# A change to a kernel

A Trainium2 kernel in Tile. Each change is traced through the code before it is run; then its result is given, and at the end why.

## The inputs

From the reference program:

~~~python
D_MODEL = 1024
BATCH = 1
SEQ = 512
DEPTH = 2
N_A_LAYERS = DEPTH // 2
N_B_LAYERS = DEPTH - N_A_LAYERS
SSM_GROUP = 16
SSM_GROUPS = D_MODEL // SSM_GROUP
SSM_STATE = 64
DT_MIN = 1e-3
DT_MAX = 1e-1
HEAD_DIM = 64
N_HEADS = D_MODEL // HEAD_DIM
DILATED_BRANCHES = ((128, 1), (512, 4), (2048, 16))
N_BRANCHES = len(DILATED_BRANCHES)
BRANCH_WIDTH = N_HEADS * HEAD_DIM
Q_WIDTH = N_BRANCHES * BRANCH_WIDTH
D_FF = 4 * D_MODEL
BLOCK = 128
EPS = 1e-6
NEG = -1e30
kernel_name = "yoco_s5_dilated_attn_hybrid"
_drawn_inputs = setup_inputs
def setup_inputs(seed: int = 0) -> dict:
    key = jax.random.key(seed)
    ks = jax.random.split(key, 24)
    f32 = jnp.float32
    def nrm(k, shape, std):
        return jax.random.normal(k, shape, f32) * std
    n_idx = jnp.arange(SSM_STATE, dtype=f32)
    gp = (N_A_LAYERS, SSM_GROUPS, SSM_STATE)
    return {
        "x": nrm(ks[0], (BATCH, SEQ, D_MODEL), 1.0),
        "c": nrm(ks[1], (BATCH, D_MODEL), 1.0),
        "ln_g": 1.0 + nrm(ks[2], (DEPTH, 2, D_MODEL), 0.02),
        "ada_w": nrm(ks[3], (DEPTH, 2, D_MODEL, 3 * D_MODEL), 0.5 * D_MODEL ** -0.5),
        "ada_b": nrm(ks[4], (DEPTH, 2, 3 * D_MODEL), 0.02),
        "ssm_lam_re": -0.5 + nrm(ks[5], gp, 0.01),
        "ssm_lam_im": math.pi * n_idx + nrm(ks[6], gp, 0.01),
        "ssm_log_dt": jax.random.uniform(ks[7], (N_A_LAYERS, SSM_GROUPS), f32, math.log(DT_MIN), math.log(DT_MAX)),
        "ssm_b_re": nrm(ks[8], gp + (SSM_GROUP,), (2 * SSM_GROUP) ** -0.5),
        "ssm_b_im": nrm(ks[9], gp + (SSM_GROUP,), (2 * SSM_GROUP) ** -0.5),
        "ssm_c_re": nrm(ks[10], (N_A_LAYERS, SSM_GROUPS, SSM_GROUP, SSM_STATE), 0.5),
        "ssm_c_im": nrm(ks[11], (N_A_LAYERS, SSM_GROUPS, SSM_GROUP, SSM_STATE), 0.5),
        "ssm_d": nrm(ks[12], (N_A_LAYERS, D_MODEL), 1.0),
        "ssm_w_glu": nrm(ks[13], (N_A_LAYERS, D_MODEL, 2 * D_MODEL), D_MODEL ** -0.5),
        "kv_g": 1.0 + nrm(ks[14], (D_MODEL,), 0.02),
        "kv_ada_w": nrm(ks[15], (D_MODEL, 2 * D_MODEL), 0.5 * D_MODEL ** -0.5),
        "kv_ada_b": nrm(ks[16], (2 * D_MODEL,), 0.02),
        "w_kv": nrm(ks[17], (D_MODEL, 2 * Q_WIDTH), D_MODEL ** -0.5),
        "attn_w_q": nrm(ks[18], (N_B_LAYERS, D_MODEL, Q_WIDTH), D_MODEL ** -0.5),
        "attn_w_o": nrm(ks[19], (N_B_LAYERS, BRANCH_WIDTH, D_MODEL), BRANCH_WIDTH ** -0.5),
        "mlp_w1": nrm(ks[20], (DEPTH, D_MODEL, D_FF), D_MODEL ** -0.5),
        "mlp_w2": nrm(ks[21], (DEPTH, D_FF, D_MODEL), D_FF ** -0.5),
        "final_g": 1.0 + nrm(ks[22], (D_MODEL,), 0.02),
    }
def setup_inputs(seed=0):
    import zlib
    import numpy as np
    out = dict(_drawn_inputs(seed))
    spreads = {}
    factors = {'ln_g': 4.254, 'ssm_lam_re': 8.0, 'kv_g': 8.0, 'kv_ada_b': 8.0, 'final_g': 2.835}
    for name, (base, spread) in spreads.items():
        noise = np.random.default_rng([zlib.crc32(name.encode()), seed]).standard_normal(out[name].shape)
        drawn = base * np.exp(spread * noise) if base else spread * noise
        out[name] = __import__('jax').numpy.asarray(drawn.astype(out[name].dtype))
    for name, factor in factors.items():
        out[name] = (out[name] * factor).astype(out[name].dtype)
    return out
~~~

## The kernel

This version passes the check below. Parts that the changes do not touch are left out, as marked.

~~~python
import math
from contextlib import ExitStack, contextmanager
import concourse.bass as bass
import concourse.tile as tile
from concourse import mybir
from concourse._compat import with_exitstack
F32 = mybir.dt.float32
F32R = mybir.dt.float32r
AF = mybir.ActivationFunctionType
ALU = mybir.AluOpType
P = 128
D = 1024
KT = D // P
T = 512
FF = 4 * D
L = 8
NC = T // L
GI = 32
EPS = 1e-6
MAGIC = 1.5 * 2.0 ** 23
TWO_PI_1 = 6.28125
TWO_PI_2 = 0.0019350051879882812
TWO_PI_3 = 2.0 * math.pi - TWO_PI_1 - TWO_PI_2
NEG = -1e30
C_ID = 0
C_ONE = 128
C_SWAP = 256
C_DK = 384
C_SG = 416
C_REP = 418
C_MSK = 546
C_BLK = 562
C_MOD = 566
C_N = 598
HALF = [slice(0, T // 2), slice(T // 2, T)]
M_W = [64 * (qb + 1) + (256 if qb else 128) for qb in range(4)]
# ... lines 37 to 69 left out
class Trunk:
    def __init__(self, ctx, tc, a, out):
        self.tc, self.nc, self.a, self.out = tc, tc.nc, a, out
        self.dbg = {}
        self.sb = ctx.enter_context(tc.tile_pool(name="sb", bufs=1))
        self.ps = ctx.enter_context(tc.tile_pool(name="ps", bufs=1, space=bass.MemoryType.PSUM))
        self.dram = ctx.enter_context(tc.tile_pool(name="dr", bufs=1, space=bass.MemoryType.DRAM))
        self.n = 0
    def t(self, shape, tag, bufs=1, dt=F32):
        self.n += 1
        return self.sb.tile(shape, dt, name=f"{tag}_{self.n}", tag=tag, bufs=bufs)
    def w(self, shape, dt=F32):
        return self.t(shape, "W", 13, dt)
    def hid(self, shape, dt=F32):
        return self.t(shape, "hid", 4, dt)
    def mm_ps(self):
        self.n += 1
        return self.ps.tile([P, 512], F32, name=f"mm{self.n}", tag="mm", bufs=4)
    def aux_ps(self):
        self.n += 1
        return self.ps.tile([P, 512], F32, name=f"aux{self.n}", tag="aux", bufs=4)
# ... lines 91 to 127 left out
    def vectors(self):
        nc = self.nc
        self.vec = {}
        for gi, (grp, n, nat) in enumerate(self.vec_rows):
            pt = self.aux_ps()
            nc.tensor.transpose(pt[:, 0:n], nat, self.ident[0:n, 0:n])
            col = self.t([P, n], f"vcol{gi}")
            nc.scalar.copy(col, pt[:, 0:n])
            o = 0
            for name, _, m in grp:
                self.vec[name] = col[:, o:o + m]
                o += m
    def load_x(self):
        nc, a = self.nc, self.a
        xn = [self.hid([P, 4, 512]) for _ in range(2)]
        xv = a["x"][0].rearrange("(c i l) (s f) -> i s c l f", i=2, l=4, s=2)
        for i in range(2):
            for s in range(2):
                nc.sync.dma_start(xn[i][s * 64:(s + 1) * 64], xv[i, s])
        self.x_nat = xn
        self.h = [self.t([P, T], f"h{k}") for k in range(KT)]
    def norm_x(self):
        nc = self.nc
        xn = self.x_nat
        ss = self.t([P, L], "ss")
        junk = self.t([P, 512], "sqs")
        for l in range(L):
            nc.scalar.activation(junk, xn[l // 4][:, l % 4], AF.Square, accum_out=ss[:, l:l + 1])
        pt = self.aux_ps()
        nc.tensor.matmul(pt[:, 0:L], self.swap, ss, start=True, stop=True)
        self.rs = self.t([P, L], "rs")
        nc.scalar.activation(self.rs, pt[:, 0:L], AF.Sqrt, bias=self.eps, scale=1.0 / D)
        self.xg = [self.w([P, 16, L, 16]) for _ in range(2)]
    def scale_x(self, hf):
        for l in range(L):
            self.nc.scalar.activation(self.xg[hf][:, :, l], self.x_nat[l // 4][:, l % 4, hf * 256:(hf + 1) * 256]
                                      .rearrange("p (g c) -> p g c", c=16), AF.Identity, scale=self.rs[:, l:l + 1])
    def transpose_x(self, fts):
        nc = self.nc
        for ft in fts:
            for hb in range(2):
                pt = self.mm_ps().rearrange("p (r s c) -> p r s c", r=4, s=2)
                for r in range(4):
                    nc.tensor.transpose(pt[:, r], self.x_nat[hb][:, r, ft * P:(ft + 1) * P], self.ident)
                for s in range(2):
                    hv = self.h[ft + 4 * s].rearrange("p (c l) -> p l c", l=L)
                    nc.scalar.copy(hv[:, hb * 4:hb * 4 + 4], pt[:, :, s, :])
    def skip(self):
        nc = self.nc
        pt = self.aux_ps()
        nc.tensor.transpose(pt[0:32, 0:64], self.dn.rearrange("g e c -> g (e c)"), self.ident[0:64, 0:64])
        self.dT = self.t([32, 64], "dT")
        nc.scalar.copy(self.dT, pt[0:32, 0:64])
# ... lines 181 to 193 left out
    def ada_load(self, fts):
# ... lines 195 to 208 left out
        return tiles
    def ada_dot(self, pa, tiles, ks):
        nc = self.nc
        n = tiles[0].shape[-1]
        for k in ks:
            for j in range(4):
                nc.tensor.matmul(pa[j * 32:(j + 1) * 32, 0:n], self.cb[:, k], tiles[k][:, j // 2, j % 2],
                                 start=(k == 0), stop=(k == KT - 1), tile_position=(0, j * 32))
# ... lines 217 to 240 left out
        def finish():
            nc.vector.tensor_copy(m.rearrange("p i f s g -> p (i f s g)"), pm[:, 0:ng * 6])
            nc.vector.scalar_tensor_tensor(m[:, 1], m[:, 1], 1.0, m[:, 2], ALU.add, ALU.mult)
        return finish
    def ssm_in_tr(self, ft):
        nc = self.nc
        self.unit[ft] = self.unit[ft] or {}
        self.unit[ft]["ups"] = []
        xg = self.xg[ft // 2]
        for hb in range(2):
            pt = self.mm_ps().rearrange("p (g x) -> p g x", g=4)
            for j in range(4):
                g = ft % 2 * 8 + hb * 4 + j
                nc.tensor.transpose(pt[:, j], xg[:, g].rearrange("p l c -> p (l c)"), self.ident)
            self.unit[ft]["ups"].append(pt)
    def ssm_in(self, ft):
        nc = self.nc
        u = self.unit[ft]
        ut = u["uu"][:, 0]
        for hb, pt in enumerate(u["ups"]):
            sh, g = [self.mod[ft][:, i, :, hb * 4:hb * 4 + 4].rearrange("p s g -> p g s")
                     .unsqueeze(3).broadcast_to([P, 4, 2, NC]) for i in range(2)]
            uv = ut[:, hb * 4:hb * 4 + 4].rearrange("p g (s c) -> p g s c", s=2)
            nc.vector.tensor_tensor(uv, pt.rearrange("p g (s c) -> p g s c", s=2), g, ALU.mult)
            nc.vector.tensor_tensor(uv, uv, sh, ALU.add)
    def cmul(self, eng, outr, outi, ar, ai, br, bi, t1, t2):
        eng.tensor_tensor(outr, ar, br, ALU.mult)
        eng.tensor_tensor(t1, ai, bi, ALU.mult)
        eng.tensor_tensor(outi, ar, bi, ALU.mult)
        eng.tensor_tensor(t2, ai, br, ALU.mult)
        eng.tensor_tensor(outr, outr, t1, ALU.subtract)
        eng.tensor_tensor(outi, outi, t2, ALU.add)
    def pinned(self, *only):
        @contextmanager
        def cm():
            start = len(self.nc.cur_bb.bb.instructions)
            yield
            last = {}
            nc = self.nc
            engines = [e.engine for e in only or (nc.tensor, nc.scalar, nc.vector, nc.gpsimd)]
            for i in self.nc.cur_bb.bb.instructions[start:]:
                if i.engine not in engines:
                    continue
                if i.engine in last:
                    self.after(i, last[i.engine])
                last[i.engine] = i
        return cm()
    def ssm_params(self):
        nc, a = self.nc, self.a
        v = nc.vector
        G = 64
# ... lines 292 to 320 left out
        def two(y):
            return y.unsqueeze(1).broadcast_to([G, 2, G])
# ... lines 323 to 355 left out
        for vw, o, sgn in ((bn.rearrange("g i (n c) -> g c (i n)", c=16), bc[0], ((1, 1), (-1, 1))),
                           (cn.rearrange("g c i n -> g c (i n)"), bc[1], ((1, -1), (1, 1)))):
            for hb in range(2):
# ... lines 359 to 362 left out
                for j in range(2):
# ... lines 364 to 367 left out
                    for i in range(2):
                        od, pd = ov[i * 64:i * 64 + 64], pv[(i ^ j) * 64:(i ^ j) * 64 + 64]
                        if sgn[j][i] == 1:
                            nc.scalar.copy(od, pd)
                        else:
                            nc.scalar.mul(od, pd, -1.0)
        self.dn = dn
        self.q, self.qx = q, qx
    def ssm_powers(self):
# ... lines 377 to 379 left out
        G = 64
# ... lines 381 to 393 left out
        for s in range(2):
            rows = slice(s * 64, s * 64 + 64)
            v.tensor_copy(rq[rows], pt[rows, 2:5, s * GI:(s + 1) * GI])
        self.r8 = rq[:, 2]
# ... lines 398 to 400 left out
        while n < 8:
            br = pwr[:, n - 1:n].broadcast_to([P, n, G])
            bi = pwi[:, n - 1:n].broadcast_to([P, n, G])
            lo, hi = slice(8 - 2 * n, 8 - n), slice(8 - n, 8)
            self.cmul(pool, pcr[:, lo], pci[:, lo], pcr[:, hi], pci[:, hi], br, bi, t3[:, 0:n], t4[:, 0:n])
            m = min(n, 7 - n)
# ... lines 407 to 422 left out
        def grow(n, o, m):
            br = er[:, :, n:n + 1].broadcast_to([P, GI, m])
            bi = ei[:, :, n:n + 1].broadcast_to([P, GI, m])
            a, b = slice(o, o + m), slice(n + o, n + o + m)
            self.cmul(v, er[:, :, b], ei[:, :, b], er[:, :, a], ei[:, :, a], br, bi, ew[:, 0, :, 0:m], ew[:, 1, :, 0:m])
        for n in (1, 2, 4, 8):
# ... lines 429 to 433 left out
    def pw4(self, i, ft, s, n):
        g = s * GI + ft * 8
        return self.pw[i][:, 0:n, g:g + 8].rearrange("p l g -> p g l").unsqueeze(3).broadcast_to([P, 8, n, 16])
    def ch4(self, x, i, ft, s, n):
        g = s * GI + ft * 8
        return x[:, i, g:g + 8].unsqueeze(2).broadcast_to([P, 8, n, 16])
    def ssm_p_tiles(self, ft):
        u = self.unit[ft] = self.unit[ft] or {}
        u["pp"] = self.w([P, 16, 8, 16])
        u["pT"] = self.w([P, 16, P])
        u["zs"] = self.w([P, 4, 8, NC])
        u["uu"] = (self.w if ft < 2 else self.hid)([P, 2, 8, P])
    def ssm_p(self, ft, s, eng):
        u = self.unit[ft]
        pp = u["pp"][:, s * 8:s * 8 + 8]
        tp = u["zs"][:, 2 * s:2 * s + 2].rearrange("p i g c -> p (i g c)").rearrange("p (g l c) -> p g l c", g=8, c=16)
        eng.tensor_tensor(pp, self.pw4(2, ft, s, 8), self.ch4(self.bT, 0, ft, s, 8), ALU.mult)
        eng.tensor_tensor(tp, self.pw4(3, ft, s, 8), self.ch4(self.bT, 1, ft, s, 8), ALU.mult)
        eng.tensor_tensor(pp, pp, tp, ALU.add)
    def ssm_p_tr(self, ft, s):
        nc = self.nc
        u = self.unit[ft]
        for hb in (2 * s, 2 * s + 1):
            pt = self.aux_ps().rearrange("p (g x) -> p g x", g=4)
            for j in range(4):
                nc.tensor.transpose(pt[:, j], u["pp"][:, hb * 4 + j].rearrange("p l c -> p (l c)"), self.ident)
            nc.scalar.copy(u["pT"][:, hb * 4:hb * 4 + 4], pt)
    def ssm_q(self, ft, eng):
        nc = self.nc
# ... lines 463 to 466 left out
        for s in range(2):
            g = s * GI + ft * 8
            g8 = slice(s * 8, s * 8 + 8)
            b8 = bz[:, 0:512].rearrange("p (g x) -> p g x", x=32)[:, g8, 16:32]
            tb = fl[:, 896:1024].rearrange("p (g c) -> p g c", c=16)
            c0 = [self.pw[4 + i][:, g:g + 8].unsqueeze(2).broadcast_to([P, 8, 16]) for i in range(2)]
            eng.tensor_tensor(b8, c0[0], self.bT[:, 0, g:g + 8], ALU.mult)
            eng.tensor_tensor(tb, c0[1], self.bT[:, 1, g:g + 8], ALU.mult)
            eng.tensor_tensor(b8, b8, tb, ALU.add)
            nc.scalar.copy(q[:, g8, 0], self.cT[:, 0, g:g + 8])
            qs = q[:, g8, 1:8]
            tq = fl[:, 0:896].rearrange("p (g l c) -> p g l c", g=8, c=16)
            eng.tensor_tensor(qs, self.pw4(0, ft, s, 7), self.ch4(self.cT, 0, ft, s, 7), ALU.mult)
            eng.tensor_tensor(tq, self.pw4(1, ft, s, 7), self.ch4(self.cT, 1, ft, s, 7), ALU.mult)
            eng.tensor_tensor(qs, qs, tq, ALU.subtract)
        dk = u["dk"] = self.t([32, 16, 32], "rstd", 2)
        for s in range(2):
# ... lines 484 to 486 left out
    def ssm_k(self, ft):
# ... lines 488 to 491 left out
        for j in range(4):
            for i in range(3):
                for q_ in range(4):
                    g = j * 4 + q_
                    o = pk[q_ * 32:(q_ + 1) * 32, j]
                    if i == 0:
                        nc.tensor.matmul(o, bz[:, 32 * g + 16:32 * g + 48], q[:, g, 0:8].rearrange("p l c -> p (l c)"),
                                         start=True, stop=False)
                    elif i == 1:
                        nc.tensor.matmul(o[:, 16:], bz[:, 32 * g:32 * g + 32], q[:, g, 0:7].rearrange("p l c -> p (l c)"),
                                         start=False, stop=False)
                    else:
                        nc.tensor.matmul(o[:, 0:32], self.ident[0:32, 0:32], dk[:, g],
                                         start=False, stop=True, tile_position=(0, q_ * 32))
        u["pk"] = pk
    def ssm_k_copy(self, ft):
        nc = self.nc
        u = self.unit[ft]
        pk = u["pk"]
        mt = u["mt"] = self.mt[ft % 2]
        for a_ in range(4):
            z0 = 2 * a_ * 16
            ar = slice(a_ * 32, (a_ + 1) * 32)
            for q_ in range(4):
                nc.scalar.copy(mt[ar, q_, :, z0:], pk[q_ * 32:(q_ + 1) * 32, :, 0:P - z0])
    def ssm_d(self, ft):
        nc = self.nc
        u = self.unit[ft]
        ut, pT = u["uu"][:, 0], u["pT"]
        rt = u["rt"] = self.t([P, 8, NC], "sqs")
        nc.scalar.copy(rt[:, :, 1:], self.r8[:, ft * 8:ft * 8 + 8].unsqueeze(2).broadcast_to([P, 8, NC - 1]))
        nc.vector.memset(rt[:, :, 0], 0.0)
        pd = u["d"] = []
        for i in range(2):
            d = self.mm_ps().rearrange("p (g c) -> p g c", g=8)
            for gi in range(8):
                for s in range(2):
                    nc.tensor.matmul(d[s * 64:(s + 1) * 64, gi], pT[:, s * 8 + gi, i * 64:(i + 1) * 64],
                                     ut[:, gi, s * 64:(s + 1) * 64], start=True, stop=True)
            pd.append(d)
    def ssm_scan(self, ft, eng):
        nc = self.nc
        v = nc.vector
        u = self.unit[ft]
        gs = slice(ft * 8, ft * 8 + 8)
        er, ei = [x[:, gs] for x in self.rot]
        rt = u["rt"]
# ... lines 539 to 546 left out
        v.tensor_tensor(zr, zr, tm, ALU.add)
        v.tensor_tensor(zi, tn, zi, ALU.subtract)
        fl = "p g c -> p (g c)"
        for z, w in ((zr, wr), (zi, wi)):
            v.tensor_tensor_scan(w.rearrange(fl), rt.rearrange(fl), z.rearrange(fl), 0.0, ALU.mult, ALU.add)
        S = u["S"] = u["zs"][:, 0:2].rearrange("p i g c -> p (i g c)").rearrange("p (g s c) -> p g s c", s=2, c=NC)
        v.memset(S[:, :, :, 0], 0.0)
        n = NC - 1
        wr, wi, er, ei = [x[:, :, 0:n] for x in (wr, wi, er, ei)]
        for i, (a1, b1, op) in enumerate(((er, ei, ALU.subtract), (ei, er, ALU.add))):
            ta = self.t([P, 8, NC], "sg", 2)[:, :, 0:n]
            tb = self.t([P, 8, NC], "sg", 2)[:, :, 0:n]
            eng.tensor_tensor(ta, wr, a1, ALU.mult)
            eng.tensor_tensor(tb, wi, b1, ALU.mult)
            for s in range(2):
                rows = slice(s * 64, s * 64 + 64)
                v.tensor_tensor(S[i * 64:i * 64 + 64, :, s, 1:], ta[rows], tb[rows], op)
    def ssm_out(self, ft):
# ... lines 565 to 568 left out
        for hb in range(2):
            py = self.aux_ps().rearrange("p (g x) -> p g x", g=4)
            for jj in range(4):
                gi = hb * 4 + jj
                for s in range(2):
                    g = s * 8 + gi
                    nc.tensor.matmul(py[s * 64:(s + 1) * 64, jj], ut[:, gi, s * 64:(s + 1) * 64],
                                     mt[:, g % 4, g // 4], start=True, stop=False)
                for s in range(2):
                    g = s * 8 + gi
                    nc.tensor.matmul(py[s * 64:(s + 1) * 64, jj], S[:, gi, s],
                                     q[:, g].rearrange("p l c -> p (l c)"), start=False, stop=True)
            nc.scalar.copy(y[:, :, hb * 4:hb * 4 + 4], py.rearrange("p g (l c) -> p l g c", l=L))
        u["y"] = y
    def ssm_out_tr(self, ft):
# ... lines 584 to 594 left out
        for s in range(2):
            nc.scalar.copy(uz[:, 2 * s], z[s])
            self.z[ft + 4 * s] = (uz[:, 2 * s], uz[:, 2 * s + 1])
        def finish():
            for s in range(2):
                nc.vector.tensor_tensor(uz[:, 2 * s + 1], z[s], uz[:, 2 * s].bitcast(F32), ALU.subtract)
        return finish
    def next_weights(self, depth=3):
        while self.stream and len(self.ready) <= depth:
            self.ready.append(self.weights(self.stream.pop(0)))
        return self.ready.pop(0)
    def weight_stream(self):
        a = self.a
        w = a["ssm_w_glu"][0]
        s = [[w[:, ob * P:(ob + 1) * P], w[:, D + ob * P:D + (ob + 1) * P]] for ob in range(KT)]
        for layer in range(2):
            w1, w2 = a["mlp_w1"][layer], a["mlp_w2"][layer]
            for q in range(4):
                s += [[w1[:, q * D + c * 256:q * D + c * 256 + 256]] for c in range(4)]
                s += [[w2[q * D:(q + 1) * D, c * 256:c * 256 + 256]] for c in range(4)]
            if layer == 0:
                wk, wq, wo = a["w_kv"], a["attn_w_q"][0], a["attn_w_o"][0]
                for pair in range(KT):
                    if pair % 2 == 0:
                        s += [[wk[:, 3 * D + b * D + pair * P:3 * D + b * D + pair * P + 256]] for b in range(3)]
                    s += [[w_[:, b * D + pair * P:b * D + pair * P + P] for w_ in (wk, wq)] for b in range(3)]
                s += [[wo[:, c * 256:c * 256 + 256]] for c in range(4)]
        return s
    def weights(self, aps):
        nc = self.nc
        raw = self.w([P, KT, 256])
        o = 0
        for ap in aps:
            n = ap.shape[1]
            nc.sync.dma_start(raw[:, :, o:o + n], ap.rearrange("(k p) n -> p k n", p=P))
            o += n
        wh = self.w([P, KT, 256], F32R)
        nc.scalar.copy(wh, raw)
        wl = self.w([P, KT, 256], F32R)
        nc.vector.tensor_tensor(wl, raw, wh.bitcast(F32), ALU.subtract)
        return wh, wl
    def linear(self, w, u, outs, order=range(KT)):
        for i, o in enumerate(outs):
            for _ in self.linear_steps([x[:, :, i * P:(i + 1) * P] for x in w], u, o, order):
                pass
    def linear_steps(self, w, u, o, order=range(KT), stop=True, start=True):
        nc = self.nc
        wh, wl = w
        for k in order:
            uh, ul = u[k]
            nc.tensor.matmul(o, wh[:, k], uh, start=(start and k == order[0]), stop=False)
            nc.tensor.matmul(o, wh[:, k], ul, start=False, stop=False)
            nc.tensor.matmul(o, wl[:, k], uh, start=False, stop=(stop and k == order[-1]))
            yield
    def side(self, n):
        ends, self.ends = self.ends, []
        for _ in range(min(n, len(self.jobs))):
            self.ends.append(self.jobs.pop(0)())
        if not self.jobs:
            ends, self.ends = ends + self.ends, []
        for end in ends:
            end()
    def after(self, i, j):
        self.tc.add_manual_dep(
            i, j.name, mybir.DependencyInfo(mybir.DependencyClass.NoSync, mybir.DependencyReason.DATA), reason="order")
    def h_add(self, k, src, gate, stats, cs=slice(0, T)):
        nc = self.nc
        self.mark = nc.vector.scalar_tensor_tensor(self.h[k][:, cs], src[:, cs], gate[:, k:k + 1], self.h[k][:, cs],
                                                   ALU.mult, ALU.add).ins
        if stats:
            self.square(k, cs)
    def square(self, k, cs):
        nc = self.nc
        if k == 0:
            self.sq = self.t([P, T], "sqs")
        t = self.sq if k == 0 else self.t([P, T], "rstd" if k == KT - 1 else "sg", 2)
        nc.scalar.activation(t[:, cs], self.h[k][:, cs], AF.Square)
        if k == KT - 1:
            self.sq_last = t
        elif k:
            nc.vector.tensor_tensor(self.sq[:, cs], self.sq[:, cs], t[:, cs], ALU.add)
    def last_pair(self, wt, u, post, stats=True):
        ps = [self.mm_ps(), self.mm_ps()]
        for half in range(2):
            cs = HALF[half]
            uc = [(x[:, cs], y[:, cs]) for x, y in u]
            for j in range(2):
                for _ in self.linear_steps([x[:, :, j * P:(j + 1) * P] for x in wt], uc, ps[j][:, cs]):
                    pass
                post(j, ps, cs)
            self.rstd(half)
    def glu(self, gate):
        nc = self.nc
        u = [self.z[k] for k in range(KT)]
        for ob in range(KT):
            wt = self.next_weights(1 if ob < 2 else 3)
            sg = self.t([P, T], "sg", 2)
            def post(j, ps, cs):
                if j:
                    nc.scalar.activation(sg[:, cs], ps[1][:, cs], AF.Sigmoid)
                    nc.vector.tensor_tensor(sg[:, cs], ps[0][:, cs], sg[:, cs], ALU.mult)
                    self.h_add(ob, sg, gate, True, cs)
            if ob < KT - 1:
                ps = [self.mm_ps(), self.mm_ps()]
                self.linear(wt, u, ps, (0, 4, 1, 5, 2, 6, 3, 7))
                post(1, ps, slice(0, T))
                self.side(2)
            else:
                self.last_pair(wt, u, post)
    def rstd(self, half):
        nc = self.nc
        pa = self.aux_ps()
        for tb in range(2):
            ts = slice((half * 2 + tb) * P, (half * 2 + tb + 1) * P)
            for i, x in enumerate((self.sq, self.sq_last)):
                nc.tensor.matmul(pa[:, 256 + tb:257 + tb], x[:, ts], self.ones[:, 0:1], start=(i == 0), stop=(i == 1))
        r = self.t([P, 2], "rcol", 2)
        nc.scalar.activation(r, pa[:, 256:258], AF.Sqrt, bias=self.eps, scale=1.0 / D)
        nc.vector.reciprocal(r, r)
        self.rcol[half] = r
        if not self.columns_only:
            for tb in range(2):
                nc.tensor.matmul(pa[:, tb * P:(tb + 1) * P], r[:, tb:tb + 1].broadcast_to([P, P]), self.ident,
                                 start=True, stop=True)
            self.r[half] = pa[:, 0:256]
    def gain(self, g, scale, tag):
        o = self.t([P, KT], tag)
        self.nc.vector.scalar_tensor_tensor(o, scale, 1.0, g, ALU.add, ALU.mult)
        return o
    def modulate(self, g, shift, tiles):
        nc = self.nc
        u = [(tiles[k % 4][:, k // 4 * 2], tiles[k % 4][:, k // 4 * 2 + 1]) for k in range(KT)]
        for half in range(2):
            cs = HALF[half]
            for k in range(KT):
                t = self.t([P, 256], "sg", 2)
                uh, ul = [x[:, cs] for x in u[k]]
                nc.vector.scalar_tensor_tensor(t, self.h[k][:, cs], g[:, k:k + 1], self.r[half], ALU.mult, ALU.mult)
                nc.scalar.activation(uh, t, AF.Identity, bias=shift[:, k:k + 1])
                nc.vector.scalar_tensor_tensor(ul, t, shift[:, k:k + 1], uh.bitcast(F32), ALU.add, ALU.subtract)
        return u
    def uz_tiles(self):
        return [self.t([P, 4, T], f"uz{k}", dt=F32R) for k in range(4)]
    def hid_tiles(self):
        return [self.hid([P, 4, T], F32R) for _ in range(4)]
    def mlp(self, layer, ada, after=None):
        nc = self.nc
        lng = self.vec["ln_g"][:, (layer * 2 + 1) * 8:(layer * 2 + 2) * 8]
        g = self.gain(lng, ada[:, 8:16], f"gm{layer}")
        u = self.modulate(g, ada[:, 0:8], self.hid_tiles())
        gate = ada[:, 16:24]
        for q in range(4):
            ht = self.uz_tiles()
            hu = [(ht[k % 4][:, k // 4 * 2], ht[k % 4][:, k // 4 * 2 + 1]) for k in range(KT)]
            def act(f, ps):
                rl = self.t([P, T], "sg", 2)
                nc.scalar.activation(rl, ps, AF.Relu)
                nc.scalar.activation(hu[f][0], rl, AF.Square)
                nc.vector.tensor_tensor(rl, rl, rl, ALU.mult)
                nc.vector.tensor_tensor(hu[f][1], rl, hu[f][0].bitcast(F32), ALU.subtract)
            if q == 0:
                wt = [self.next_weights(), self.next_weights()]
                ps = [self.mm_ps(), self.mm_ps(), self.aux_ps(), self.aux_ps()]
                for half in range(2):
                    cs = HALF[half]
                    uc = [(x[:, cs], y[:, cs]) for x, y in u]
                    steps = [self.linear_steps([x[:, :, i % 2 * P:i % 2 * P + P] for x in wt[i // 2]], uc, ps[i][:, cs])
                             for i in range(4)]
                    for _ in range(KT):
                        for st in steps:
                            next(st)
                for i in range(4):
                    act(i, ps[i])
                self.side(2)
            for c in range(2 if q == 0 else 0, 4):
                wt = self.next_weights()
                ps = [self.mm_ps(), self.mm_ps()]
                self.linear(wt, u, ps)
                for j in range(2):
                    act(c * 2 + j, ps[j])
                self.side(1)
            for c in range(4):
                wt = self.next_weights()
                if q == 3 and c == 3:
                    self.last_pair(wt, hu, lambda j, ps, cs: self.h_add(6 + j, ps[j], gate, True, cs))
                    continue
                ps = [self.mm_ps(), self.mm_ps()]
                self.linear(wt, hu, ps)
                for j in range(2):
                    self.h_add(c * 2 + j, ps[j], gate, q == 3)
                self.side(1)
    def masks(self):
        nc = self.nc
        self.msk = self.t([P, sum(M_W)], "bz", dt=mybir.dt.bfloat16)
        m = self.w([P, sum(M_W)])
        nc.sync.dma_start(m, self.a["msk"])
        nc.gpsimd.tensor_copy(self.msk, m)
    def attn_scores(self, pair, u, kq):
        nc = self.nc
        qb, e = u // 2, u % 2
        n = 32 * (qb + 1)
        W = M_W[qb]
        rows = slice(e * 64, e * 64 + 64)
        ps = self.aux_ps()
        k1, q1 = kq[0]
        nc.tensor.matmul(ps[:, 2 * n:2 * n + P], q1[rows, qb * P:(qb + 1) * P], k1[rows, qb * P:(qb + 1) * P],
                         start=True, stop=True)
        if qb:
            nc.tensor.matmul(ps[:, 2 * n + P:2 * n + 2 * P], q1[rows, qb * P:(qb + 1) * P],
                             k1[rows, (qb - 1) * P:qb * P], start=True, stop=True)
        for b in (1, 2):
            kb, q_b = kq[b]
            kv_ = kb.rearrange("p (j r) -> p r j", r=4)
            qv = q_b.rearrange("p (j r) -> p r j", r=4)
            for r in range(4):
                nc.tensor.matmul(ps[r * 32:(r + 1) * 32, (b - 1) * n:b * n], qv[rows, r, qb * 32:(qb + 1) * 32],
                                 kv_[rows, r, 0:n], start=True, stop=True, tile_position=(e * 64, r * 32))
        o = sum(M_W[:qb])
        st = self.t([P, 4], "st", 4)
        nc.vector.tensor_tensor_reduce(ps[:, 0:W], ps[:, 0:W], self.msk[:, o:o + W], 1.0, -3e38,
                                       ALU.add, ALU.max, st[:, 0:1])
        nc.vector.tensor_scalar(st[:, 1:2], st[:, 0:1], -0.125, None, ALU.mult)
        p = self.t([P, T], "sg", 2)
        nc.scalar.activation(p[:, 0:W], ps[:, 0:W], AF.Exp, bias=st[:, 1:2], scale=0.125, accum_out=st[:, 2:3])
        nc.vector.reciprocal(st[:, 3:4], st[:, 2:3])
        return p, st
    def attn_turn(self, u, p, pt):
        nc = self.nc
        qb = u // 2
        n = 32 * (qb + 1)
        pp = self.aux_ps().rearrange("p (i x) -> p i x", i=4)
        for i in range(2):
            nc.tensor.transpose(pp[0:n, i], p[:, i * n:(i + 1) * n], self.ident)
        for i in range(2 if qb else 1):
            nc.tensor.transpose(pp[:, 2 + i], p[:, 2 * n + i * P:2 * n + (i + 1) * P], self.ident)
        pt = pt.rearrange("p (i x) -> p i x", i=4)
        if qb == 3:
            nc.vector.tensor_copy(pt, pp)
        else:
            nc.scalar.copy(pt[0:n, 0:2], pp[0:n, 0:2])
            w = 4 if qb else 3
            nc.vector.tensor_copy(pt[:, 2:w], pp[:, 2:w])
        return pt
    def attn_out(self, pair, u, pt, st, v, po, on):
        nc = self.nc
        qb, e = u // 2, u % 2
        n = 32 * (qb + 1)
        hd = (2 * pair + e) % 4
        vc = slice(hd * 64, hd * 64 + 64)
        oc = po[:, u * 64:u * 64 + 64]
        nc.tensor.matmul(oc, pt[:, 2], v[0][:, qb, vc], start=True, stop=False)
        if qb:
            nc.tensor.matmul(oc, pt[:, 3], v[0][:, qb - 1, vc], start=False, stop=False)
        for b in (1, 2):
            for r in range(4):
                rows = slice(r * 32, r * 32 + 32)
                nc.tensor.matmul(oc[rows], pt[0:n, b - 1, rows], v[b][0:n, r, vc],
                                 start=False, stop=(b == 2), tile_position=(0, r * 32))
        nc.vector.tensor_scalar(on[:, e * 64:e * 64 + 64], oc, st[:, 3:4], None, ALU.mult)
    def attention(self, adaq, adakv):
        nc, a = self.nc, self.a
        gk = self.gain(self.vec["kv_g"], adakv[:, 8:16], "gk")
        gq = self.gain(self.vec["ln_g"][:, 16:24], adaq[:, 8:16], "gq")
        ukv = self.modulate(gk, adakv[:, 0:8], self.hid_tiles())
        uq = self.modulate(gq, adaq[:, 0:8], self.uz_tiles())
        hs = self.dram.tile([KT, P, T], F32, name="h_spill")
        for k in range(KT):
            nc.sync.dma_start(hs[k], self.h[k])
        ow = [None] * KT
        kqs, vs, oparts = [None] * KT, [None] * 4, []
        def proj_v(quad):
            vs[quad] = []
            for b in range(3):
                wt = self.next_weights(2)
                n = quad * 3 + b
                if n % 2 == 0:
                    self.v2 = self.w([P, 2, 4, 256])
                vt = self.v2[:, n % 2]
                for half in range(2):
                    ps = self.mm_ps().rearrange("p (t n) -> p t n", t=2)
                    first = n == 0
                    order = [(j, k) for j in range(2) for k in range(KT)]
                    if first:
                        order = [(j, k) for k in range(KT) for j in range(2)]
                    for j, k in order:
                        tb = half * 2 + j
                        us = []
                        for x in ukv[k]:
                            us.append(x[:, tb * P:(tb + 1) * P] if b == 0 else
                                      x.rearrange("p (j r) -> p r j", r=4)[:, tb])
                        wh, wl = wt[0][:, k], wt[1][:, k]
                        nc.tensor.matmul(ps[:, j], us[0], wh, start=(k == 0 and not (first and j)), stop=False)
                        nc.tensor.matmul(ps[:, j], us[0], wl, start=False, stop=False)
                        nc.tensor.matmul(ps[:, j], us[1], wh, start=False,
                                         stop=(k == KT - 1 and not (first and j == 0)))
                        yield 0.327
                    nc.scalar.copy(vt[:, half * 2:half * 2 + 2], ps)
                vs[quad].append(vt)
        def proj_kq(pair):
            ta = self.w([P, 4, T])
            tb_ = self.w([P, 4, T])
            kq = [(ta[:, 0], ta[:, 1]), (ta[:, 2], ta[:, 3]), (tb_[:, 0], tb_[:, 1])]
            for b in range(3):
                wt = self.next_weights(2)
                for i, u in enumerate((ukv, uq)):
# ... lines 900 to 902 left out
                    if i == 0:
                        nc.scalar.copy(kq[b][0], ps)
                    elif b == 0:
                        nc.vector.tensor_copy(kq[b][1].rearrange("p (b r i) -> p b i r", b=4, r=4),
                                              ps.rearrange("p (b i r) -> p b i r", b=4, r=4))
                    else:
                        nc.vector.tensor_copy(kq[b][1], ps)
            kqs[pair] = (kq, [tb_[:, 2], tb_[:, 3]])
        uo = []
        def split_o(k):
            if not uo:
                self.uo_tiles = self.uz_tiles()
            oh, ol = [self.uo_tiles[k % 4][:, k // 4 * 2 + i] for i in range(2)]
            nc.scalar.copy(oh, ow[k])
            nc.vector.tensor_tensor(ol, ow[k], oh.bitcast(F32), ALU.subtract)
            uo.append((oh, ol))
        def out_part():
            while ow[KT - 2] is None:
                yield None
            for k in range(KT - 1):
                split_o(k)
            for c in range(2):
                wt = self.next_weights(2)
                for j in range(2 - c):
                    ps = self.mm_ps()
                    w = (wt[0][:, :, j * P:j * P + P], wt[1][:, :, j * P:j * P + P])
                    for _ in self.linear_steps(w, uo, ps, range(KT - 1), False):
                        yield 0.64
                    oparts.append((w, ps))
                if c == 1:
                    oparts.append(((wt[0][:, :, P:], wt[1][:, :, P:]), None))
        def feed():
            for pair in range(KT):
                if pair % 2 == 0:
                    yield from proj_v(pair // 2)
                yield from proj_kq(pair)
            yield from out_part()
        steps = feed()
        state = [0.0]
        def fill(t):
            state[0] += t
            while state[0] > 0:
                c = next(steps, None)
                if c is None:
                    state[0] = 0.0
                    return
                state[0] -= c
        KQ, V = 6 * 8 * 0.64, 12 * 8 * 0.327
        with self.pinned(nc.tensor):
            fill(KQ + V + 6)
            nxt = self.attn_scores(0, 0, kqs[0][0])
            turn_back = None
            for pair in range(KT):
                per = (KQ + V * (pair % 2) if pair < KT - 1 else 3 * 7 * 0.64) / 24
                po = self.mm_ps()
                for u in range(8):
                    p, st = nxt
                    pt = self.attn_turn(u, p, kqs[pair][1][u % 2])
                    fill(per)
                    if u < 7:
                        nxt = self.attn_scores(pair, u + 1, kqs[pair][0])
                    elif pair < KT - 1:
                        nxt = self.attn_scores(pair + 1, 0, kqs[pair + 1][0])
                    fill(per)
                    if turn_back:
                        turn_back()
                        turn_back = None
                    if u % 2 == 0:
                        on = self.t([P, P], f"vnat{u // 2 % 2}")
                    self.attn_out(pair, u, pt, st, vs[pair // 2], po, on)
                    fill(per)
                    if u % 2:
                        def turn_back(qb=u // 2, on=on, po=po, pair=pair):
                            nc.tensor.transpose(po[:, qb * P:(qb + 1) * P], on, self.ident)
                            if qb == 3:
                                o = ow[pair] = self.t([P, T], f"h{pair}")
                                nc.vector.tensor_copy(o.rearrange("p (b i r) -> p b r i", b=4, r=4),
                                                      po.rearrange("p (b r i) -> p b r i", b=4, r=4))
            fill(1000)
            turn_back()
        split_o(KT - 1)
        self.h = [self.t([P, T], f"h{k}") for k in range(KT)]
        for k in range(KT):
            nc.sync.dma_start(self.h[k], hs[k])
        gate = adaq[:, 16:24]
        for m in range(4):
            w, ps = oparts[m]
            part = ps is not None
            if not part:
                ps = self.mm_ps()
            for _ in self.linear_steps(w, uo, ps, [KT - 1] if part else range(KT), True, not part):
                pass
            self.h_add(m, ps, gate, True)
        wt = self.next_weights()
        ps = [self.mm_ps(), self.mm_ps()]
        self.linear(wt, uo, ps)
        for j in range(2):
            self.h_add(4 + j, ps[j], gate, True)
        self.last_pair(self.next_weights(), uo, lambda j, ps, cs: self.h_add(6 + j, ps[j], gate, True, cs))
    def final(self):
        nc = self.nc
        g = self.vec["final_g"]
        f = []
        for k in range(KT):
            if k % 4 == 0:
                ft = self.w([P, 4, T])
            f.append(ft[:, k % 4])
        for half in range(2):
            cs = HALF[half]
            for k in range(KT):
                nc.scalar.activation(f[k][:, cs], self.h[k][:, cs], AF.Identity, scale=g[:, k:k + 1])
            for tb in range(2):
                ts = slice((half * 2 + tb) * P, (half * 2 + tb + 1) * P)
                o = self.w([P, D])
                for hf in range(2):
                    pt = self.aux_ps()
                    for k in range(4):
                        nc.tensor.transpose(pt[:, k * P:(k + 1) * P], f[hf * 4 + k][:, ts], self.ident)
                    ov = o[:, hf * 512:(hf + 1) * 512]
                    r = self.rcol[half][:, tb:tb + 1]
                    if hf:
                        nc.scalar.activation(ov, pt, AF.Identity, scale=r)
                    else:
                        nc.vector.tensor_scalar(ov, pt, r, None, ALU.mult)
                nc.sync.dma_start(self.out[0, ts], o)
    def ada_jobs(self, w, ncols, b, tag, shared=(1,)):
        nc = self.nc
        nk = ncols // P
        o = self.t([P, nk], tag)
        part = self.t([P, nk * 4], "apart", 2)
        def job(c0):
            raw = self.w([P, KT, 256])
            nc.sync.dma_start(raw, w[:, c0:c0 + 256].rearrange("(k p) n -> p k n", p=P))
            if c0 // 256 % 4 in shared:
                for k in range(KT):
                    nc.scalar.activation(raw[:, k], raw[:, k], AF.Identity, scale=self.cs[:, k:k + 1])
                for n in (4, 2, 1):
                    nc.gpsimd.tensor_tensor(raw[:, 0:n], raw[:, 0:n], raw[:, n:2 * n], ALU.add)
                acc, tr = raw[:, 0], raw[:, 1]
            else:
                acc, tr = self.t([P, 256], "aacc"), raw[:, 0]
                nc.vector.tensor_scalar(acc, raw[:, 0], self.cs[:, 0:1], None, ALU.mult)
                for k in range(1, KT):
                    nc.vector.scalar_tensor_tensor(acc, raw[:, k], self.cs[:, k:k + 1], acc, ALU.mult, ALU.add)
            def tail():
                i = nc.vector.transpose(tr, acc)
                if tr is not raw[:, 0] and self.mark is not None:
                    self.after(i.ins, self.mark)
                nc.vector.tensor_reduce(part[:, c0 // 32:c0 // 32 + 8], tr.rearrange("p (n i) -> p n i", i=32),
                                        mybir.AxisListType.X, ALU.add)
                if c0 + 256 == ncols:
                    finish()
            return tail
        def finish():
            pa = self.aux_ps()
            pv = part.rearrange("p (k c) -> p c k", c=4)
            for c in range(4):
                nc.tensor.matmul(pa[c * 32:(c + 1) * 32, 0:nk], self.cst[:, C_MOD:C_MOD + 32], pv[:, c],
                                 start=True, stop=True, tile_position=(0, c * 32))
            nc.vector.tensor_tensor(o, pa[:, 0:nk], b, ALU.add)
        for c0 in range(0, ncols, 256):
            self.jobs.append(lambda c0=c0: job(c0))
        return o
    def ssm(self, pool, dve):
        self.mod = [None] * 4
        self.vectors_load()
        w0 = self.ada_load([0])
# ... lines 1070 to 1094 left out
        for n in range(4):
# ... lines 1096 to 1111 left out
                if n == 0:
                    mod_end = self.ada_first([1, 2, 3], d1)
                self.ssm_in_tr(n + 1)
                self.ssm_q(n + 1, pool)
                self.ssm_p(n + 1, 1, dve)
            if n == 0:
                mod_end()
            else:
                end()
            if n < 3:
                self.ssm_p_tr(n + 1, 1)
            self.ssm_k_copy(n)
            if n == 0:
                self.scale_x(1)
        self.ssm_out(3)
        self.ssm_out_tr(3)()
    def run(self):
        nc, a = self.nc, self.a
        stop = getattr(self, "stop", None)
        self.jobs, self.ends, self.mark = [], [], None
        self.r, self.rcol, self.columns_only = [None] * 2, [None] * 2, False
        self.stream, self.ready = self.weight_stream(), []
        self.setup()
        self.z = [None] * KT
        self.unit = [None] * 4
        pool, dve = nc.gpsimd, nc.vector
        self.ssm_params()
        with self.pinned():
            self.ssm(pool, dve)
        ab = self.vec["ada_b"]
        gate = self.ada_jobs(a["ada_w"][0, 0][:, 2 * D:], D, ab[:, 16:24], "ada00", ())
        self.side(4)
        ada01 = self.ada_jobs(a["ada_w"][0, 1], 3 * D, ab[:, 24:48], "ada01")
        self.glu(gate)
        if stop == "h1":
            return
        self.side(len(self.jobs))
        adaq = self.ada_jobs(a["ada_w"][1, 0], 3 * D, ab[:, 48:72], "ada10")
        adakv = self.ada_jobs(a["kv_ada_w"], 2 * D, self.vec["kv_b"], "adakv")
        ada11 = self.ada_jobs(a["ada_w"][1, 1], 3 * D, ab[:, 72:96], "ada11")
        self.mlp(0, ada01)
        if stop == "h2":
            return
        self.side(len(self.jobs))
        self.masks()
        self.attention(adaq, adakv)
        if stop == "h3":
            return
        self.columns_only = True
        self.mlp(1, ada11)
        if stop == "h4":
            return
        self.final()
@with_exitstack
def trunk_kernel(ctx, tc, a, out):
    Trunk(ctx, tc, a, out).run()
_INS = ["x", "c", "ln_g", "ada_w", "ada_b", "ssm_lam_re", "ssm_lam_im", "ssm_log_dt", "ssm_b_re", "ssm_b_im",
        "ssm_c_re", "ssm_c_im", "ssm_d", "ssm_w_glu", "kv_g", "kv_ada_w", "kv_ada_b", "w_kv",
        "attn_w_q", "attn_w_o", "mlp_w1", "mlp_w2", "final_g"]
def kernel(**inputs):
    import numpy as _np
    import concourse.bacc as _bacc
    import concourse.tile as _tile
    from concourse import mybir as _mybir
    from concourse.bass_utils import run_bass_kernel_spmd as _run
    nc = _bacc.Bacc("TRN2", target_bir_lowering=False, num_devices=1)
    arrays, args = {}, {}
    given = {name: inputs[name] for name in _INS}
    given.update(_constants())
    for name, value in given.items():
        v = _np.ascontiguousarray(value)
        arrays[f"in_{name}_dram"] = v
        args[name] = nc.dram_tensor(f"in_{name}_dram", v.shape, _mybir.dt.from_np(v.dtype),
                                    kind="ExternalInput").ap()
    out = nc.dram_tensor("out_0_dram", (1, T, D), F32, kind="ExternalOutput").ap()
    with _tile.TileContext(nc, schedule_with_timeline_sim=True) as tc:
        trunk_kernel(tc, args, out)
    r = _run(nc, [arrays], core_ids=[0])
    return r.results[0]["out_0_dram"]
~~~

## The check

Each version is built for the chip and then run in the instruction-level simulator with its race detector on. The run must end, and the outputs must be finite and agree with the reference within bounds. A version can fail by a data race, a semaphore race, a deadlock, NaN or inf, wrong values, a read of memory that it has not written, or a refusal by the build. The simulator fills memory that was never written with NaN and refuses most reads of bytes that still belong to an earlier tile. Tile gives a tile its slot at its first write; tiles of one tag take their slots in the order in which the code first writes them, while other ready work may be reordered; a deadlock over slots is found when the kernel is built.

## Change 1, to the kernel above

~~~diff
--- before.py
+++ after.py
@@ -629,9 +629,11 @@
             nc.sync.dma_start(raw[:, :, o:o + n], ap.rearrange("(k p) n -> p k n", p=P))
             o += n
         wh = self.w([P, KT, 256], F32R)
-        nc.scalar.copy(wh, raw)
         wl = self.w([P, KT, 256], F32R)
-        nc.vector.tensor_tensor(wl, raw, wh.bitcast(F32), ALU.subtract)
+        for i in range(2):
+            ks = slice(i * 4, i * 4 + 4)
+            nc.scalar.copy(wh[:, ks], raw[:, ks])
+            nc.vector.tensor_tensor(wl[:, ks], raw[:, ks], wh[:, ks].bitcast(F32), ALU.subtract)
         return wh, wl
     def linear(self, w, u, outs, order=range(KT)):
         for i, o in enumerate(outs):
@@ -737,12 +739,11 @@
         return [self.t([P, 4, T], f"uz{k}", dt=F32R) for k in range(4)]
     def hid_tiles(self):
         return [self.hid([P, 4, T], F32R) for _ in range(4)]
-    def mlp(self, layer, ada, after=None):
+    def mlp(self, layer, ada, gate):
         nc = self.nc
         lng = self.vec["ln_g"][:, (layer * 2 + 1) * 8:(layer * 2 + 2) * 8]
         g = self.gain(lng, ada[:, 8:16], f"gm{layer}")
         u = self.modulate(g, ada[:, 0:8], self.hid_tiles())
-        gate = ada[:, 16:24]
         for q in range(4):
             ht = self.uz_tiles()
             hu = [(ht[k % 4][:, k // 4 * 2], ht[k % 4][:, k // 4 * 2 + 1]) for k in range(KT)]
@@ -765,7 +766,7 @@
                             next(st)
                 for i in range(4):
                     act(i, ps[i])
-                self.side(2)
+                self.side(3)
             for c in range(2 if q == 0 else 0, 4):
                 wt = self.next_weights()
                 ps = [self.mm_ps(), self.mm_ps()]
@@ -782,7 +783,7 @@
                 self.linear(wt, hu, ps)
                 for j in range(2):
                     self.h_add(c * 2 + j, ps[j], gate, q == 3)
-                self.side(1)
+                self.side(2 if c == 0 else 1)
     def masks(self):
         nc = self.nc
         self.msk = self.t([P, sum(M_W)], "bz", dt=mybir.dt.bfloat16)
@@ -851,7 +852,7 @@
                 nc.tensor.matmul(oc[rows], pt[0:n, b - 1, rows], v[b][0:n, r, vc],
                                  start=False, stop=(b == 2), tile_position=(0, r * 32))
         nc.vector.tensor_scalar(on[:, e * 64:e * 64 + 64], oc, st[:, 3:4], None, ALU.mult)
-    def attention(self, adaq, adakv):
+    def attention(self, adaq, adakv, gate):
         nc, a = self.nc, self.a
         gk = self.gain(self.vec["kv_g"], adakv[:, 8:16], "gk")
         gq = self.gain(self.vec["ln_g"][:, 16:24], adaq[:, 8:16], "gq")
@@ -984,7 +985,6 @@
         self.h = [self.t([P, T], f"h{k}") for k in range(KT)]
         for k in range(KT):
             nc.sync.dma_start(self.h[k], hs[k])
-        gate = adaq[:, 16:24]
         for m in range(4):
             w, ps = oparts[m]
             part = ps is not None
@@ -1139,26 +1139,33 @@
         with self.pinned():
             self.ssm(pool, dve)
         ab = self.vec["ada_b"]
-        gate = self.ada_jobs(a["ada_w"][0, 0][:, 2 * D:], D, ab[:, 16:24], "ada00", ())
+        def ada(n, gate):
+            c0, c1 = (2, 3) if gate else (0, 2)
+            return self.ada_jobs(a["ada_w"][n // 2, n % 2][:, c0 * D:c1 * D], (c1 - c0) * D,
+                                 ab[:, n * 24 + c0 * 8:n * 24 + c1 * 8], f"ada{n}{c0}")
+        gates = [ada(0, True)]
         self.side(4)
-        ada01 = self.ada_jobs(a["ada_w"][0, 1], 3 * D, ab[:, 24:48], "ada01")
-        self.glu(gate)
+        ada1 = ada(1, False)
+        self.glu(gates[0])
         if stop == "h1":
             return
         self.side(len(self.jobs))
-        adaq = self.ada_jobs(a["ada_w"][1, 0], 3 * D, ab[:, 48:72], "ada10")
+        gates.append(ada(1, True))
         adakv = self.ada_jobs(a["kv_ada_w"], 2 * D, self.vec["kv_b"], "adakv")
-        ada11 = self.ada_jobs(a["ada_w"][1, 1], 3 * D, ab[:, 72:96], "ada11")
-        self.mlp(0, ada01)
+        ada2 = ada(2, False)
+        gates.append(ada(2, True))
+        ada3 = ada(3, False)
+        gates.append(ada(3, True))
+        self.mlp(0, ada1, gates[1])
         if stop == "h2":
             return
         self.side(len(self.jobs))
         self.masks()
-        self.attention(adaq, adakv)
+        self.attention(ada2, adakv, gates[2])
         if stop == "h3":
             return
         self.columns_only = True
-        self.mlp(1, ada11)
+        self.mlp(1, ada3, gates[3])
         if stop == "h4":
             return
         self.final()
~~~

### Trace

1. Hunks in order.
- `weights`: the copy to `wh` and the subtract into `wl` become two passes over k-tiles 0..3 and 4..7; tag "W" (13 slots), ScalarE and VectorE.
- `mlp` signature: `gate` becomes a parameter, and the `ada[:, 16:24]` view goes.
- `mlp`, q == 0: `self.side(2)` becomes `self.side(3)`.
- `mlp`, second loop: `self.side(1)` becomes 2 at c == 0.
- `attention`: `gate` becomes a parameter, and its local view goes.
- `run`: each 3072-column job set is split into shift/scale (2048 columns) and gate (1024 columns), queued in a new order under tags `f"ada{n}{c0}"`. The first gate also loses its `()` for `shared`.

2. `weights`: is every byte of both tiles written? `ks = slice(i * 4, i * 4 + 4)` gives 0:4 and 4:8, all KT = 8 rows of [P, 8, 256]. The subtract for half i reads `raw[:, ks]` and `wh[:, ks].bitcast(F32)`, both written earlier in code order. All operands are SBUF, start at partition 0 and are fp32-sized. Covered.

3. Could the interleaving deadlock slots in "W"? First writes remain raw, wh, wl. While `wl` waits for a slot, raw and wh are held, as they were with whole-tile operations. The second `wh` copy comes after the first `wl` subtract in code but needs no new slot and does not depend on `wl`. Nothing that releases an older W tile depends on this `wl` before its turn. No cycle arises here.

4. New indices. `ada(0, True)`: c0, c1 = 2, 3; weights 2D:3D, ncols 1024, bias `ab[:, 16:24]`, the old values. `ada(1, False)`: layer 0, sub 1, columns 0:2048, bias 24:40. `ada(1, True)`: bias 40:48. `ada(2, ...)`: index [1, 0], bias 48:64 and 64:72. `ada(3, ...)`: index [1, 1], 72:88 and 88:96. These match the old ranges 24:48, 48:72 and 72:96. Readers of the non-gate tiles use only 0:8 and 8:16, inside 16 columns; `h_add` reads `gate[:, k:k + 1]`, k up to 7, inside 8.

5. Tags and space. New tags are ada02, ada12, ada20, ada22, ada30 and ada32, with the names ada10 and adakv kept. All are distinct with one slot each, so a long-lived gate is not displaced by another of these. Old columns: 8+24+24+16+24 = 96; new: 8+16+8+16+16+8+16+8 = 96. "apart" shrinks from 96 to 64 fp32 at the maximum.

6. First gate with default `shared=(1,)`. Job c0 = 256 now scales `raw[:, k]` on ScalarE by `self.cs[:, k:k+1]`, then GpSimd adds 4, 2 and 1 rows. Row 0 ends as the sum over eight k. `acc, tr = raw[:, 0], raw[:, 1]`: row 1 is no longer needed when the transpose writes it. `self.mark` is None here and is tested. GpSimd touches SBUF only. `side(4)` empties the queue, and `if not self.jobs` appends the four tails, so `finish()` is traced before `self.glu(gates[0])`.

7. Is `ada1` complete before mlp 0? 2048/256 = 8 jobs, and glu calls `side(2)` for ob 0..6. The fourth call pops jobs 6 and 7, the queue empties, and all tails run, finish included. `modulate` reads it afterwards. The later `self.side(len(self.jobs))` does nothing.

8. Main suspicion: `gates[1]` is queued only just before `self.mlp(0, ada1, gates[1])`. Is it written before the first `h_add`? It has four jobs.
- q = 0: `side(3)` pops jobs 0, 1, 2; three tails are kept in `self.ends`.
- c = 2: `side(1)` pops job 3, then runs tails 0, 1, 2.
- c = 3: `side(1)` pops job 4 (adakv), then runs tail 3. There `c0 + 256 == ncols` (768 + 256 = 1024) holds and `finish()` writes `o`.
- The second loop's c = 0 then reads `gate` in `h_add`.
The write precedes the read in traced order, exactly one call ahead; with `side(2)` it would have been late. This is the line that closes it.

9. Remaining counts. Jobs queued: 4 + 8 + 8 + 4 + 8 + 4 = 36. Calls: q = 0 gives 3 + 1 + 1 + 2 + 1 + 1 + 1 = 10; q = 1 and 2 give 4 + 5 = 9 each, reaching 28; q = 3 gives 4 + 2 + 1 + 1 = 8, since c = 3 continues. Total 36, and the last call finds the queue empty and runs every tail. ada2, adakv, ada3 and both later gates are written before attention. mlp 1 calls `side` with no jobs and no ends.

10. "apart" has two slots and now serves six sets in mlp 0. Does a third set write before the first is read? Tails run in job order; set n's `finish()` runs inside its last tail, and set n+2's first `tensor_reduce` is traced after all tails of set n+1. Slot release follows the finish matmuls of set n, so the order is forward. Each set fills nk*4 columns: 8 per job times 4 jobs = 32 for a gate, 64 for a pair.

11. "aacc" has one slot. Three jobs at once: jobs 0 and 2 use aacc while 1 is shared. Job 2's first write waits for tail 0's transpose, traced at the next `side`. That transpose is pinned after `self.mark`, still glu's last `h_add` since q = 0 has none yet. It does not wait on gate 1, so no cycle. For `side(2)` at c = 0, a second aacc user B may wait for A's tail, pinned after the `h_add` of c = 1. That `h_add` needs the next weight pair, already allocated before A and B, and not B itself.

12. W occupancy near `side(3)`. After two `next_weights()`, five wh/wl pairs take 10 slots and three job raws take 3: exactly 13. Weights #5 wait for pairs #0 and #1, freed by the q = 0 matmuls, which need no later W tile. Job 3's raw comes after that, with gate 1 needing only jobs 0..3. At c = 0: pairs #4..#7 take 8, plus raws j4, j5, j6 for 11. Weights #8 wait for pair #4's matmuls or tail 4's release; the c = 0 `h_add` needs neither #8 nor j5. Progress continues.

13. PSUM for the new early finish: one aux slot of four, when the two `rstd` tiles and two q = 0 aux outputs may hold the others. `modulate` and `act` release them and neither reads gate 1. The finish matmuls write disjoint 32-partition groups, read by one VectorE add through Tile dependencies.

14. Left-out lines (`ada_first`, `ssm`, part of `proj_kq`) show no use of the removed parameters in what is printed; nothing is inferred about them.

15. Weighing: no fault was found. The riskiest new access is the read of `gates[1]` in mlp 0's first `h_add`, closed by tail 3 running in the c = 3 `side(1)`. Next is slot pressure in W and aacc, whose waits all lead to work independent of the blocked tile. The forecast is a pass.

Verdict before the run: it passes the check (chance of passing: 88 in 100).

### Result

The version passed the check.

## Why change 1 passed

A near version read memory that it had not written, or went out of bounds:

~~~text
RuntimeError: Attempt to read data for sbuf tensor ada12_299_2344 (id: 209) accessed memory that's uninitialized
~~~

From that version to this one:

~~~diff
--- before.py
+++ after.py
@@ -630,7 +630,9 @@
             o += n
         wh = self.w([P, KT, 256], F32R)
-        nc.scalar.copy(wh, raw)
         wl = self.w([P, KT, 256], F32R)
-        nc.vector.tensor_tensor(wl, raw, wh.bitcast(F32), ALU.subtract)
+        for i in range(2):
+            ks = slice(i * 4, i * 4 + 4)
+            nc.scalar.copy(wh[:, ks], raw[:, ks])
+            nc.vector.tensor_tensor(wl[:, ks], raw[:, ks], wh[:, ks].bitcast(F32), ALU.subtract)
         return wh, wl
     def linear(self, w, u, outs, order=range(KT)):
@@ -765,5 +767,5 @@
                 for i in range(4):
                     act(i, ps[i])
-                self.side(2)
+                self.side(3)
             for c in range(2 if q == 0 else 0, 4):
                 wt = self.next_weights()
@@ -782,5 +784,5 @@
                 for j in range(2):
                     self.h_add(c * 2 + j, ps[j], gate, q == 3)
-                self.side(1)
+                self.side(2 if c == 0 else 1)
     def masks(self):
         nc = self.nc
~~~

The narrowest place is the first read of `gates[1]`, by `h_add` in `mlp(0, ...)` at q = 0, second loop, c = 0. Its four jobs are queued immediately before that call, and `finish()` writes the tile only inside the tail of the fourth. Tails run one `side` call after their jobs. With `self.side(3)`, jobs 0 to 2 are popped there, job 3 at c = 2, and tail 3 runs in the c = 3 call, before the gate is read.

The near version had `self.side(2)`: jobs 0 and 1, then job 2 at c = 2, job 3 at c = 3. Tail 3 would run only in the c = 0 call of the second loop, which follows the `h_add`. Its message names `ada12`, which is `f"ada{n}{c0}"` with n = 1 and c0 = 2: the gate tile. A read traced ahead of its only write has no dependency to wait for; that rule comes from the order in the code, and the message shows the result.

The weight columns and bias ranges of the split sets match the old ones, with 96 columns before and after; the tags are distinct from each other, as step 5 lists them.

On a chip. No chip run of this version is shown, and a pass in the simulator leaves that open.

The trace in hindsight. Step 8 decided it: it ran the `side` calls by hand, found tail 3 one call ahead of the read, and said that `side(2)` "would have been late", which the near run confirms. Step 9's 36 pops for 36 jobs recount correctly.

Step 13 is false in "one aux slot of four, when the two `rstd` tiles and two q = 0 aux outputs may hold the others": 2 + 2 = 4, so all four could be held and the finish tile would then wait for `modulate` or `act`. Its conclusion stands, since neither reads gate 1.

Step 3 closed on an assertion about releases, and step 14 rested on left-out lines. The pass settles, for the checker, the slot doubts of steps 3, 11, 12 and 13.

To carry over. When a deferred producer is split and queued nearer to its consumer, count by hand the calls that pop its jobs and run its tails, and check that the last tail is traced before the first read.
